# S5 prologue: the first block's modulation moved from VectorE to ScalarE, and the waits around the second set of chunk-map strips rearranged

A Trainium2 kernel in raw Bass, reviewed for correctness before it was run.

## The reference

~~~python
import math
import jax, jax.numpy as jnp
from jax import lax
import numpy as np
D_MODEL = 1024
BATCH = 1
SEQ = 256
DEPTH = 2
N_EVEN = (DEPTH + 1) // 2
N_ODD = DEPTH // 2
RMS_EPS = 1e-6
SSM_GROUP = 16
SSM_GROUPS = D_MODEL // SSM_GROUP
SSM_STATE = 64
SSM_CHUNK = 128
DT_MIN = 1e-3
DT_MAX = 1e-1
MLA_HEADS = 16
MLA_NOPE = 64
MLA_ROPE = 32
MLA_V = 64
MLA_QK = MLA_NOPE + MLA_ROPE
MLA_Q_RANK = 384
MLA_KV_RANK = 256
ROPE_THETA = 10000.0
Q_BLOCK = 128
FFN_DIM = 2816
N_EXPERTS = 8
TOP_K = 2
EXPERT_DIM = 1792
kernel_name = 'hybrid_s5_mla_moe_sandwich_adaln'
def rms_norm(x, g):
    xf = x.astype(jnp.float32)
    y = xf * lax.rsqrt(jnp.mean(xf * xf, axis=-1, keepdims=True) + RMS_EPS)
    return (y * g.astype(jnp.float32)).astype(x.dtype)
def modulate(h, shift, scale):
    return h * (1 + scale[:, None, :]) + shift[:, None, :]
def cmul(ar, ai, br, bi):
    return ar * br - ai * bi, ar * bi + ai * br
def s5_mixer(u, a_re, a_im, log_dt, b_re, b_im, c_re, c_im, d, w_glu):
    bsz, seq, _ = u.shape
    f32 = jnp.float32
    a_re = a_re.astype(f32)
    a_im = a_im.astype(f32)
    dt = jnp.exp(log_dt.astype(f32))[:, None]
    mag = jnp.exp(a_re * dt)
    ab_re, ab_im = mag * jnp.cos(a_im * dt), mag * jnp.sin(a_im * dt)
    den = a_re * a_re + a_im * a_im
    num_re, num_im = ab_re - 1.0, ab_im
    f_re = (num_re * a_re + num_im * a_im) / den
    f_im = (num_im * a_re - num_re * a_im) / den
    bb_re, bb_im = cmul(f_re[..., None], f_im[..., None], b_re.astype(f32), b_im.astype(f32))
    c_re = c_re.astype(f32)
    c_im = c_im.astype(f32)
    n_chunks = seq // SSM_CHUNK
    uf = u.astype(f32)
    u_chunks = uf.reshape(bsz, n_chunks, SSM_CHUNK, SSM_GROUPS, SSM_GROUP).transpose(1, 2, 0, 3, 4)
    a_el_re = jnp.broadcast_to(ab_re, (SSM_CHUNK, 1, SSM_GROUPS, SSM_STATE))
    a_el_im = jnp.broadcast_to(ab_im, (SSM_CHUNK, 1, SSM_GROUPS, SSM_STATE))
    def combine(e1, e2):
        a1r, a1i, b1r, b1i = e1
        a2r, a2i, b2r, b2i = e2
        ar, ai = cmul(a2r, a2i, a1r, a1i)
        br, bi = cmul(a2r, a2i, b1r, b1i)
        return ar, ai, br + b2r, bi + b2i
    def chunk_step(carry, u_c):
        h0r, h0i = carry
        bu_re = jnp.einsum('tbgh,gph->tbgp', u_c, bb_re)
        bu_im = jnp.einsum('tbgh,gph->tbgp', u_c, bb_im)
        acr, aci, hr, hi = lax.associative_scan(combine, (a_el_re, a_el_im, bu_re, bu_im), axis=0)
        pr, pi = cmul(acr, aci, h0r[None], h0i[None])
        hr = hr + pr
        hi = hi + pi
        y = jnp.einsum('tbgp,ghp->tbgh', hr, c_re) - jnp.einsum('tbgp,ghp->tbgh', hi, c_im)
        return (hr[-1], hi[-1]), y
    h_init = (jnp.zeros((bsz, SSM_GROUPS, SSM_STATE), f32), jnp.zeros((bsz, SSM_GROUPS, SSM_STATE), f32))
    _, ys = lax.scan(chunk_step, h_init, u_chunks)
    y = ys.transpose(2, 0, 1, 3, 4).reshape(bsz, seq, D_MODEL)
    y = (y + d.astype(f32) * uf).astype(u.dtype)
    z = jax.nn.gelu(y)
    gl = z @ w_glu
    return gl[..., :D_MODEL] * jax.nn.sigmoid(gl[..., D_MODEL:])
def rope(x, cos, sin):
    half = MLA_ROPE // 2
    xf = x.astype(jnp.float32)
    x1, x2 = xf[..., :half], xf[..., half:]
    return jnp.concatenate([x1 * cos - x2 * sin, x1 * sin + x2 * cos], axis=-1).astype(x.dtype)
def mla_mixer(h, positions, w_in, q_norm, kv_norm, w_uq, w_ukv, w_o):
    bsz, seq, _ = h.shape
    proj = h @ w_in
    cq = rms_norm(proj[..., :MLA_Q_RANK], q_norm)
    ckv = rms_norm(proj[..., MLA_Q_RANK:MLA_Q_RANK + MLA_KV_RANK], kv_norm)
    k_rope_in = proj[..., MLA_Q_RANK + MLA_KV_RANK:]
    q = (cq @ w_uq).reshape(bsz, seq, MLA_HEADS, MLA_QK)
    kv = (ckv @ w_ukv).reshape(bsz, seq, MLA_HEADS, MLA_NOPE + MLA_V)
    k_nope, v = kv[..., :MLA_NOPE], kv[..., MLA_NOPE:]
    half = MLA_ROPE // 2
    inv_freq = ROPE_THETA ** (-jnp.arange(half, dtype=jnp.float32) / half)
    ang = positions.astype(jnp.float32)[..., None, None] * inv_freq
    cos, sin = jnp.cos(ang), jnp.sin(ang)
    q = jnp.concatenate([q[..., :MLA_NOPE], rope(q[..., MLA_NOPE:], cos, sin)], axis=-1)
    k_rope = rope(k_rope_in[:, :, None, :], cos, sin)
    k = jnp.concatenate([k_nope, jnp.broadcast_to(k_rope, (bsz, seq, MLA_HEADS, MLA_ROPE))], axis=-1)
    n_blocks = seq // Q_BLOCK
    q_blocks = q.reshape(bsz, n_blocks, Q_BLOCK, MLA_HEADS, MLA_QK).transpose(1, 0, 2, 3, 4)
    key_idx = jnp.arange(seq)
    sm_scale = MLA_QK ** -0.5
    def attend(args):
        q_blk, blk = args
        q_idx = blk * Q_BLOCK + jnp.arange(Q_BLOCK)
        s = jnp.einsum('bqhd,bkhd->bhqk', q_blk, k, preferred_element_type=jnp.float32) * sm_scale
        s = jnp.where(key_idx[None, :] <= q_idx[:, None], s, -jnp.inf)
        p = jax.nn.softmax(s, axis=-1).astype(v.dtype)
        return jnp.einsum('bhqk,bkhd->bqhd', p, v)
    o = lax.map(attend, (q_blocks, jnp.arange(n_blocks)))
    o = o.transpose(1, 0, 2, 3, 4).reshape(bsz, seq, MLA_HEADS * MLA_V)
    return o @ w_o
def dense_swiglu(h, w_in, w_out):
    gu = h @ w_in
    return (jax.nn.silu(gu[..., :FFN_DIM]) * gu[..., FFN_DIM:]) @ w_out
def moe_swiglu(h, w_router, b_router, w_in, w_out):
    bsz, seq, d = h.shape
    t = h.reshape(-1, d)
    logits = (t @ w_router).astype(jnp.float32) + b_router.astype(jnp.float32)
    top_val, top_idx = lax.top_k(logits, TOP_K)
    top_w = jax.nn.softmax(top_val, axis=-1)
    comb = jnp.sum(jax.nn.one_hot(top_idx, N_EXPERTS, dtype=jnp.float32) * top_w[..., None], axis=1)
    out = jnp.zeros_like(t)
    for e in range(N_EXPERTS):
        gu = t @ w_in[e]
        y_e = (jax.nn.silu(gu[:, :EXPERT_DIM]) * gu[:, EXPERT_DIM:]) @ w_out[e]
        out = out + comb[:, e:e + 1].astype(t.dtype) * y_e
    return out.reshape(bsz, seq, d)
def setup_inputs(seed: int = 0) -> dict:
    key = jax.random.key(seed)
    ks = iter(jax.random.split(key, 32))
    f32 = jnp.float32
    def nrm(shape, scale):
        return jax.random.normal(next(ks), shape, f32) * scale
    x = nrm((BATCH, SEQ, D_MODEL), 1.0)
    c = nrm((BATCH, D_MODEL), 1.0)
    offset = jax.random.randint(next(ks), (BATCH, 1), 0, 4096, dtype=jnp.int32)
    positions = offset + jnp.arange(SEQ, dtype=jnp.int32)[None, :]
    norm_g = 1.0 + nrm((DEPTH, 4, D_MODEL), 0.01)
    w_ada = nrm((DEPTH, D_MODEL, 6 * D_MODEL), 0.5 * D_MODEL ** -0.5)
    b_ada = nrm((DEPTH, 6 * D_MODEL), 0.02)
    n_idx = jnp.arange(SSM_STATE, dtype=f32)
    ssm_a_re = -0.5 + nrm((N_EVEN, SSM_GROUPS, SSM_STATE), 0.01)
    ssm_a_im = math.pi * n_idx + nrm((N_EVEN, SSM_GROUPS, SSM_STATE), 0.01)
    ssm_log_dt = jax.random.uniform(next(ks), (N_EVEN, SSM_GROUPS), f32, math.log(DT_MIN), math.log(DT_MAX))
    ssm_b_re = nrm((N_EVEN, SSM_GROUPS, SSM_STATE, SSM_GROUP), (2 * SSM_GROUP) ** -0.5)
    ssm_b_im = nrm((N_EVEN, SSM_GROUPS, SSM_STATE, SSM_GROUP), (2 * SSM_GROUP) ** -0.5)
    ssm_c_re = nrm((N_EVEN, SSM_GROUPS, SSM_GROUP, SSM_STATE), (2 * SSM_STATE) ** -0.5)
    ssm_c_im = nrm((N_EVEN, SSM_GROUPS, SSM_GROUP, SSM_STATE), (2 * SSM_STATE) ** -0.5)
    ssm_d = nrm((N_EVEN, D_MODEL), 1.0)
    ssm_w_glu = nrm((N_EVEN, D_MODEL, 2 * D_MODEL), D_MODEL ** -0.5)
    ffn_w_in = nrm((N_EVEN, D_MODEL, 2 * FFN_DIM), D_MODEL ** -0.5)
    ffn_w_out = nrm((N_EVEN, FFN_DIM, D_MODEL), FFN_DIM ** -0.5)
    mla_w_in = nrm((N_ODD, D_MODEL, MLA_Q_RANK + MLA_KV_RANK + MLA_ROPE), D_MODEL ** -0.5)
    mla_q_norm = 1.0 + nrm((N_ODD, MLA_Q_RANK), 0.01)
    mla_kv_norm = 1.0 + nrm((N_ODD, MLA_KV_RANK), 0.01)
    mla_w_uq = nrm((N_ODD, MLA_Q_RANK, MLA_HEADS * MLA_QK), MLA_Q_RANK ** -0.5)
    mla_w_ukv = nrm((N_ODD, MLA_KV_RANK, MLA_HEADS * (MLA_NOPE + MLA_V)), MLA_KV_RANK ** -0.5)
    mla_w_o = nrm((N_ODD, MLA_HEADS * MLA_V, D_MODEL), (MLA_HEADS * MLA_V) ** -0.5)
    moe_w_router = nrm((N_ODD, D_MODEL, N_EXPERTS), D_MODEL ** -0.5)
    moe_b_router = nrm((N_ODD, N_EXPERTS), 0.01)
    moe_w_in = nrm((N_ODD, N_EXPERTS, D_MODEL, 2 * EXPERT_DIM), D_MODEL ** -0.5)
    moe_w_out = nrm((N_ODD, N_EXPERTS, EXPERT_DIM, D_MODEL), EXPERT_DIM ** -0.5)
    return {'x': x, 'c': c, 'positions': positions, 'norm_g': norm_g, 'w_ada': w_ada, 'b_ada': b_ada,
            'ssm_a_re': ssm_a_re, 'ssm_a_im': ssm_a_im, 'ssm_log_dt': ssm_log_dt,
            'ssm_b_re': ssm_b_re, 'ssm_b_im': ssm_b_im, 'ssm_c_re': ssm_c_re, 'ssm_c_im': ssm_c_im,
            'ssm_d': ssm_d, 'ssm_w_glu': ssm_w_glu, 'ffn_w_in': ffn_w_in, 'ffn_w_out': ffn_w_out,
            'mla_w_in': mla_w_in, 'mla_q_norm': mla_q_norm, 'mla_kv_norm': mla_kv_norm,
            'mla_w_uq': mla_w_uq, 'mla_w_ukv': mla_w_ukv, 'mla_w_o': mla_w_o,
            'moe_w_router': moe_w_router, 'moe_b_router': moe_b_router,
            'moe_w_in': moe_w_in, 'moe_w_out': moe_w_out}
def reference(x, c, positions, norm_g, w_ada, b_ada,
              ssm_a_re, ssm_a_im, ssm_log_dt, ssm_b_re, ssm_b_im, ssm_c_re, ssm_c_im,
              ssm_d, ssm_w_glu, ffn_w_in, ffn_w_out,
              mla_w_in, mla_q_norm, mla_kv_norm, mla_w_uq, mla_w_ukv, mla_w_o,
              moe_w_router, moe_b_router, moe_w_in, moe_w_out):
    c_act = jax.nn.silu(c)
    for i in range(DEPTH):
        j = i // 2
        mod = c_act @ w_ada[i] + b_ada[i]
        sh1, sc1, g1 = mod[:, :D_MODEL], mod[:, D_MODEL:2 * D_MODEL], mod[:, 2 * D_MODEL:3 * D_MODEL]
        sh2, sc2, g2 = mod[:, 3 * D_MODEL:4 * D_MODEL], mod[:, 4 * D_MODEL:5 * D_MODEL], mod[:, 5 * D_MODEL:]
        h = modulate(rms_norm(x, norm_g[i, 0]), sh1, sc1)
        if i % 2 == 0:
            h = s5_mixer(h, ssm_a_re[j], ssm_a_im[j], ssm_log_dt[j], ssm_b_re[j], ssm_b_im[j],
                         ssm_c_re[j], ssm_c_im[j], ssm_d[j], ssm_w_glu[j])
        else:
            h = mla_mixer(h, positions, mla_w_in[j], mla_q_norm[j], mla_kv_norm[j],
                          mla_w_uq[j], mla_w_ukv[j], mla_w_o[j])
        x = x + g1[:, None, :] * rms_norm(h, norm_g[i, 1])
        h = modulate(rms_norm(x, norm_g[i, 2]), sh2, sc2)
        if i % 2 == 0:
            h = dense_swiglu(h, ffn_w_in[j], ffn_w_out[j])
        else:
            h = moe_swiglu(h, moe_w_router[j], moe_b_router[j], moe_w_in[j], moe_w_out[j])
        x = x + g2[:, None, :] * rms_norm(h, norm_g[i, 3])
    return x
_drawn_inputs = setup_inputs
def setup_inputs(seed=0):
    import zlib
    import numpy as np
    out = dict(_drawn_inputs(seed))
    spreads = {}
    factors = {'norm_g': 3.461,
     'ssm_a_re': 8.0,
     'ssm_b_re': 2.941,
     'ssm_b_im': 3.047,
     'ssm_c_re': 4.09,
     'ssm_c_im': 3.07,
     'mla_q_norm': 8.0,
     'mla_kv_norm': 8.0,
     'moe_b_router': 12.352}
    for name, (base, spread) in spreads.items():
        noise = np.random.default_rng([zlib.crc32(name.encode()), seed]).standard_normal(out[name].shape)
        drawn = base * np.exp(spread * noise) if base else spread * noise
        out[name] = __import__('jax').numpy.asarray(drawn.astype(out[name].dtype))
    for name, factor in factors.items():
        out[name] = (out[name] * factor).astype(out[name].dtype)
    return out
~~~

## The kernel before

This version passed the check below.

Parts that the change does not touch are left out, as marked.

~~~python
import math
from contextlib import ExitStack
import numpy as np
import concourse.bass as bass
from concourse import mybir
F32, F32R, I32, U32 = mybir.dt.float32, mybir.dt.float32r, mybir.dt.int32, mybir.dt.uint32
ALU, ACT, AX = mybir.AluOpType, mybir.ActivationFunctionType, mybir.AxisListType
P = 128
D = 1024
DT = D // P
SEQ = 256
TT = SEQ // P
EPS = 1e-6
NG, GH, NS, L = 64, 16, 64, 8
NJ = SEQ // L
GI = NG // 2
Y_ORDER = (0, 1, 4, 5, 2, 3, 6, 7)
FFN, NE, ED, FB = 2816, 8, 1792, 256
FSTEPS, MSTEPS = FFN // FB, ED // FB
H, NOPE, ROPE, VD = 16, 64, 32, 64
QK = NOPE + ROPE
QR, KR = 384, 256
PROJ = QR + KR + ROPE
HALF = ROPE // 2
SCALE = QK ** -0.5
NEG = -1e30
RING = 6
UNIT = 2048
NSEC = 12
GATES = (2, 5, 8, 11)
# ... lines 31 to 34 left out
ROUND = float(1.5 * 2 ** 23)
PI_SAFE = 3.1415925
# ... lines 37 to 53 left out
STREAM = raw_stream()
V_GLU = 0
V_FFN = 8
V_MLA = V_FFN + 3 * FSTEPS
V_MOE = V_MLA + 12
V_ALL = V_MOE + 3 * MSTEPS * NE
RAW_OF_ADA = {n: r for r, (k, n) in enumerate(STREAM) if k == "ada"}
RAW_OF_W = {n: r for r, (k, n) in enumerate(STREAM) if k == "w"}
# ... lines 62 to 72 left out
def program(nc, x_in, c_in, pos_in, norm_g, w_ada, b_ada, a_re, a_im, log_dt, b_re, b_im, c_re, c_im, d_in,
# ... lines 74 to 76 left out
    with ctx:
        KB = 1024
        BASE = 16512
        def at(name, shape, kb, dtype=F32):
            return nc.alloc_sbuf_tensor_at(name, shape, dtype, offset=BASE + int(kb * KB))
        def sem(name):
            return ctx.enter_context(nc.semaphore(name))
        def scratch(name, shape):
            return nc.dram_tensor(name, shape, F32, kind="Internal").ap()
        RAW = at("raw", [P, RING, UNIT], 0)
        HI = at("w_hi", [P, RING, UNIT], 48, F32R)
        LO = at("w_lo", [P, RING, UNIT], 96, F32R)
        RTC = [at("s5_in_map_re", [P, GI, P], 48), at("s5_in_map_im", [P, GI, P], 96)]
        G = at("s5_g", [P, 2, GI, NJ], 56)
        M = at("s5_chunk_map", [P, NG, P], 64)
        S = at("s5_state", [P, 2, GI, NJ], 104)
        O = at("s5_out_map", [P, 2, GI, L + 1, GH], 112)
        TAB = at("s5_phase", [P, 2, GI, NJ], 148)
        XN0 = at("xn0", [P, TT, D], 156)
        U = at("s5_u", [P, NG, NJ], 156)
        RTMP = at("s5_rtmp", [P, 2, 512], 164)
        R8T = at("s5_r8", [P, GI, NJ], 168)
        TMP = at("s5_tmp", [P, GI, NJ], 172)
        STRIPS = [at("s5_strip_a", [P, 2, 4, P], 180), at("s5_strip_b", [P, 2, 4, P], 176)]
        RBLKS = [at("s5_rblk_a", [P, 2, 4, L, GH], 180), at("s5_rblk_b", [P, 2, 4, L, GH], 143)]
        BB = at("s5_bb", [P, 2, GI, GH], 184)
        UT = at("u_t", [P, DT, L, NJ], 188)
        SHIFT = at("s5_shift", [P, 2, 3 * GH], 179)
        TURN = at("s5_turns", [P, 3, 8, GI], 112)
        YR = at("s5_y", [P, DT, L, NJ], 148)
        YT = at("y_t", [P, DT, SEQ], 56)
        BN = at("b_nat", [P, 2, GI, GH], 116)
        CN = at("c_nat", [P, 2, 4, 2, NS], 120)
        CT = at("c_t", [P, 2, GI, GH], 172)
        PW = at("a_pow", [P, 2, GI, L + 1], 176)
        PWR = at("a_pow_rev", [P, 2, GI, L], 132.5)
        SM = at("s5_small", [P, 36, GI], 134.5)
        ROWS = at("param_rows", [96, P], 139)
        AROWS = at("a_rows", [96, 2, NS], 139.5)
        LDT = at("ldt_rows", [96, 2], 140)
        AT = at("a_t", [P, 96], 140.5)
        X = at("x", [P, TT, D], 144)
        TOK = at("tok", [P, TT, D], 152)
        AH = at("act_hi", [P, DT, SEQ], 160, F32R)
        AL = at("act_lo", [P, DT, SEQ], 168, F32R)
        H32 = at("act_f32", [P, DT, SEQ], 176)
        JUNK = at("junk", [P, 2, D], 176)
        JUNK0 = at("junk0", [P, 2, D], 188)
        RES = at("res_tmp", [P, 4, 512], 176)
        SG = at("glu_sig", [P, 2, TT, FB], 184)
        GTH = at("gt_hi", [P, 4, SEQ], 184, F32R)
        GTL = at("gt_lo", [P, 4, SEQ], 188, F32R)
        FS = at("ffn_silu", [P, 4, SEQ], 176)
        FP = at("ffn_prod", [P, 4, SEQ], 180)
        GROW = at("gate_row", [P, D], 192)
        WIDE = at("ada_wide", [P, 2, 256], 196)
        MROW = at("mod_rows", [4, 2, 256], 198)
        BROW = at("bias_rows", [4, 2, 256], 200)
        NROW = at("norm_rows", [4, 2, 256], 202)
        Q = at("q_tok", [P, TT, H, QK], 144)
        PR = at("mla_proj", [P, TT, PROJ], 152)
        CQH = at("cq_hi", [P, 5, SEQ], 160, F32R)
        CQL = at("cq_lo", [P, 5, SEQ], 165, F32R)
        KF = at("k_tok", [P, TT, H, QK], 176)
        VV = at("v_tok", [P, TT, H, VD], 188)
        OTH = at("o_hi", [P, DT, SEQ], 160, F32R)
        OTL = at("o_lo", [P, DT, SEQ], 168, F32R)
        QKT = at("qk_t", [QK, 2, 2, SEQ], 156)
        PB = at("probs", [P, 2, 384], 196)
        PTB = at("probs_t", [P, 2, 384], 199)
        RTM = at("rope_tmp", [P, 4, H, HALF], 199)
        C32 = at("cq_f32", [P, 5, SEQ], 176)
        ROT = at("rope_ang", [P, 8, TT, HALF], 196)
        XEH = at("xe_hi", [P, 2, DT, P], 160, F32R)
        XEL = at("xe_lo", [P, 2, DT, P], 168, F32R)
        ONE = at("one_hot", [P, 2, TT, P], 176)
        HOT = at("hot_cols", [P, 2, 2, TT], 178)
        YACC = at("y_acc", [P, TT, D], 184)
        YSB = at("y_e", [P, D], 192)
        XE32 = at("xe_f32", [P, DT, P], 192)
        EGH = at("e_hi", [P, 2, 2, P], 196, F32R)
        EGL = at("e_lo", [P, 2, 2, P], 198, F32R)
        ESI = at("e_silu", [P, 2, FB], 200)
        EPR = at("e_prod", [P, 2, FB], 202)
        TRI = at("tri", [P, P], 196)
        ONES = at("ones", [P, P], 196.5)
        WR = at("w_router_sb", [P, DT, NE], 197)
        LGT = at("lg_t", [NE, SEQ], 197.5)
        BRT = at("b_router_sb", [P, NE], 198.5)
        VG = at("v_gate_up", [P, 2, DT, 2, FB], 0)
        VDN = at("v_down", [P, 2, 2, D], 32)
        VX = at("v_x", [P, DT, P], 160)
        VY = at("v_y", [P, D], 164)
        VT = at("v_prod_t", [P, 2, 2, P], 168)
        VC = at("v_cols", [P, 2, TT], 170)
        VH = at("v_one_hot", [P, 2, TT, P], 176)
        kc = 204
        IDENT = at("ident", [P, P], kc)
        VEC = at("vec_t", [P, 88], kc + .5)
        MOD = at("mod_t", [P, NSEC, DT], kc + .875)
        CS = at("rope_cs", [P, 2, TT, HALF], kc + 1.25)
        ST = at("stats", [P, 32], kc + 1.5)
        CB = at("c_bcast", [P, DT, 32], kc + 1.625)
        MASK = at("mask", [P, SEQ], kc + 1.625)
        PT = at("one_hot_t", [P, SEQ], kc + 1.625)
        IOTA = at("iota", [P, P], kc + 2.625)
        IOTI = nc.alloc_sbuf_tensor_at("iota_i", [P, P], I32, offset=BASE + int(142 * KB))
        PS = ctx.enter_context(nc.psum_tensor("ps", [P, 8, 512], F32))
        LG = at("logits", [P, TT, NE], 200)
        M8 = at("top8", [P, TT, 8], 200.125)
        I8 = nc.alloc_sbuf_tensor_at("top8_idx", [P, TT, 8], U32, offset=BASE + int(200.25 * KB))
        IF = at("top_idx_f", [P, TT, 2], 200.375)
        WT = at("top_w", [P, 4, TT], 200.5)
        SEL = at("sel", [P, 2, TT, NE], 200.625)
        COMB = at("comb", [P, TT, NE], 200.875)
        MSK = at("chosen", [P, TT, NE], 201)
        SLOT = at("slot_of", [P, TT, NE], kc + 3.125)
        COMBP = at("comb_keep", [P, TT, NE], kc + 3.125 + 0.0625)
        POSI = nc.alloc_sbuf_tensor_at("pos_i", [P, TT], I32, offset=BASE + int((kc + 3.125 + 0.125) * KB))
        POSF = at("pos_f", [P, TT], kc + 3.125 + .15625)
        EPSC = at("eps_c", [P, 1], kc + 3.125 + .1875)
        WSL = at("slot_w", [P, 1], kc + 3.125 + .28125)
        CNT = nc.alloc_sbuf_tensor_at("expert_counts", [P, 16], I32, offset=BASE + int((kc + 3.125 + .3125) * KB))
        INVF = at("inv_freq", [P, HALF], kc + 3.125 + .21875)
# ... lines 201 to 211 left out
        vec_ps, vec_ok, ldt_ok, at_ps, ct_ps, ct_ok, cact_ok, cb_ok = sems(
            "vec_ps vec_ok ldt_ok at_ps ct_ps ct_ok cact_ok cb_ok")
        wide_ok, mrow_ok, mod_ps, mod_ok, gate_in, mask_ok = sems("wide_ok mrow_ok mod_ps mod_ok gate_in mask_ok")
        dch, ach, pch = sems("dve_chain act_chain pool_chain")
        dt_ok, tre_ok, ang_ok, fun_ok, bb_ok, shift_ok = sems("dt_ok tre_ok ang_ok fun_ok bb_ok shift_ok")
        rblk_ok, rt_ps, rt_ok, o_ok, strip_ps, strip_ok, m_zero, tab_ok = sems(
            "rblk_ok rt_ps rt_ok o_ok strip_ps strip_ok m_zero tab_ok")
        m_in = [sem(f"m_in{i}") for i in range(2)]
        n_ss, n_rt, n_tok, n_ps, n_f32, n_hi, n_lo = sems("n_ss n_rt n_tok n_ps n_f32 n_hi n_lo")
        u_ps, u_ok, v_ps, s_ok, y_ps, yr_ok, yt_ok, zh_ok, zl_ok = sems(
            "u_ps u_ok v_ps s_ok y_ps yr_ok yt_ok zh_ok zl_ok")
# ... lines 223 to 311 left out
        def map_slot(g):
            return g // GI * 16 + g // 16 % 2 * GI + g % 16
        def m_blocks(eng, part, rows):
            eng.wait_ge(m_zero, 4)
            eng.wait_ge(strip_ok, 2 * part + 2)
            for i in rows:
                for c4 in range(4):
                    p0 = 32 * c4 + GH * (c4 % 2)
                    eng.dma_start(M[GH * i:GH * (i + 1), 32 * part + c4:32 * part + 32:4, GH * i:P],
                                  STRIPS[part][p0:p0 + GH, :, :, 0:(L - i) * GH].rearrange("p x b n -> p (x b) n")).then_inc(m_in[part], 16)
        @block.sync
        def _(sp):
# ... lines 324 to 331 left out
            def load(slot, n):
# ... lines 333 to 335 left out
                for g in range(dims.get("g", 1)):
                    part = (dst[:, :, g, :], src[:, :, g, :]) if "g" in dims else (dst, src)
                    sp.dma_start(*part).then_inc(raw_in[slot], 16)
            looped = 6 * MSTEPS - 1
            for r, (kind, n) in enumerate(STREAM[:RAW_OF_W[V_MOE + looped]]):
# ... lines 341 to 385 left out
        def wait_section_free(eng, s):
            if s in GATES:
                eng.wait_ge(gate_out[GATES.index(s)], 16)
            else:
                eng.wait_ge(mod_ok, sum(1 for i in range(s + 1) if i not in GATES))
        @block.gpsimd
        def _(pool):
# ... lines 393 to 461 left out
        def _(pe):
# ... lines 463 to 486 left out
            def ada(n):
# ... lines 488 to 491 left out
                if kk == 0 and s >= 2 and s not in (6, 7):
                    old = s - 2
                    pe.wait_ge(wide_ok, old + 1)
                    if old not in GATES:
                        pe.wait_ge(mod_ok, sum(1 for i in range(old + 1) if i not in GATES))
                for k in range(2):
                    for c4 in range(4):
# ... lines 499 to 518 left out
            def norm(m, src):
                pe.wait_ge(n_tok, TT * (m + 1))
                for r in range(4):
                    if r >= 2:
                        pe.wait_ge(n_f32, DT * m + 2 * (r - 1))
                    for dt in (2 * r, 2 * r + 1):
                        for tt in range(TT):
                            last = tr(PS[:, 6 + r % 2, (dt % 2) * SEQ + tt * P:(dt % 2) * SEQ + (tt + 1) * P],
                                      src[:, tt, dt * P:(dt + 1) * P], IDENT[:, :])
                    last.then_inc(n_ps, 1)
            def norm_0():
                pe.wait_ge(n_tok, TT)
                pe.wait_ge(ct_ok, 2)
                for dt in range(DT):
                    for tt in range(TT):
                        last = tr(PS[:, dt // 2, (dt % 2) * SEQ + tt * P:(dt % 2) * SEQ + (tt + 1) * P],
                                  XN0[:, tt, dt * P:(dt + 1) * P], IDENT[:, :])
                    if dt % 2:
                        last.then_inc(n_ps, 1)
            def shuffle_inputs():
                pe.wait_ge(n_f32, DT)
                pe.wait_ge(shift_ok, 1)
                for a in range(2):
                    for b in range(2):
                        for r in range(4):
                            for c4 in range(4):
                                last = mm(PS[32 * c4:32 * c4 + 32, r, a * SEQ:(a + 1) * SEQ].rearrange("p (d j) -> p d j", d=DT),
                                          SHIFT[32 * r:32 * r + 32, a, GH - GH * b:3 * GH - GH * b],
                                          UT[32 * r:32 * r + 32, :, 2 * c4 + b, :], start=b == 0, stop=b == 1)
                last.then_inc(u_ps, 1)
            def state_inputs(hf):
                for gi in range(16 * hf, 16 * hf + 16):
                    for c in range(2):
                        for g2 in range(2):
                            last = mm(PS[g2 * NS:(g2 + 1) * NS, 2 * c + hf, (gi % 16) * NJ:(gi % 16 + 1) * NJ],
                                      RTC[c][:, gi, g2 * NS:(g2 + 1) * NS], U[:, g2 * GI + gi, :], start=True, stop=True)
                last.then_inc(v_ps, 1)
            def strips(part):
                pe.wait_ge(o_ok, (4, 9)[part])
                if part:
                    pe.wait_ge(strip_ok, 2)
                for gq in range(4):
                    for c in range(2):
                        for g2 in range(2):
                            for c4 in range(4):
                                gi = 16 * part + 4 * gq + c4
                                half = slice(g2 * NS, (g2 + 1) * NS)
                                last = mm(PS[32 * c4:32 * c4 + 32, 6 + g2, gq * P:(gq + 1) * P],
                                          BB[half, c, gi - gi % 2:gi - gi % 2 + 2, :].rearrange("p g h -> p (g h)"),
                                          O[half, c, gi, 0:L, :].rearrange("p t h -> p (t h)"), start=c == 0, stop=c == 1)
                last.then_inc(strip_ps, 1)
            def y_tile(g):
                dt, gg = divmod(g, 8)
                c4 = gg // 2
                cols = PS[32 * c4:32 * c4 + 32, dt // 2, dt % 2 * SEQ:(dt % 2 + 1) * SEQ]
                return cols.rearrange("p (t a h) -> p a t h", t=L, a=2)[:, gg % 2, :, :]
            def outputs(hf):
                pe.wait_ge(s_ok, 2 * hf + 1)
                pe.wait_ge(m_zero, 4)
                for q in (hf, hf + 2):
                    for c4 in range(4):
                        mm(PS[32 * c4:32 * c4 + 32, q, :].rearrange("p (a n) -> p a n", a=16), M[96:P, 0, 0:32],
                           M[96:P, 0:16, 0:32], start=True, stop=False)
                pe.wait_ge(m_in[hf], 16 * 32)
                dts = (2 * hf, 2 * hf + 1)
                for dt in dts:
                    for a in range(2):
                        for g2 in range(2):
# ... lines 587 to 798 left out
            norm(3, TOK)
            pe.wait_ge(n_f32, 4 * DT)
            pe.wait_ge(rc_in, 32)
            for kt in range(DT):
# ... lines 803 to 946 left out
        def _(act):
# ... lines 948 to 972 left out
            af(SM[:, 18, :], SM[:, 1, :], ACT.Exp)
            af(SM[:, 19, :], SM[:, 1, :], ACT.Tanh, scale=0.5)
            af(SM[:, 20, :], SM[:, 1, :], ACT.Exp, scale=float(L)).then_inc(fun_ok, 1)
            act.wait_ge(vec_ok, 1)
            af(ST[:, 24:32], VEC[:, 72:80], ACT.Silu).then_inc(cact_ok, 1)
# ... lines 978 to 981 left out
            def norm_stats(m, src, junk):
# ... lines 983 to 987 left out
                act.wait_ge(n_ss, m + 1)
                af(ST[:, 6:8], ST[:, 0:2], ACT.Sqrt, bias=EPSC[:, :], scale=1.0 / D).then_inc(n_rt, 1)
            def zero_map(k):
                af(M[:, 16 * k:16 * k + 16, :], IDENT[:, :].unsqueeze(1).broadcast_to([P, 16, P]), cp, scale=0.0).then_inc(m_zero, 1)
            act.wait_ge(ident_ok, 1)
            zero_map(0)
            zero_map(1)
            act.wait_ge(x_ld, 16)
            act.wait_ge(iota_ok, 1)
            norm_stats(0, XN0, JUNK0)
            def wide(s):
                act.wait_ge(ada_used, 4 * (s + 1))
                if s >= 2:
                    act.wait_ge(row_in[s % 2], 16 * (s // 2))
                af(WIDE[:, s % 2, :], PS[:, (4 if s < 6 else 6) + s % 2, 0:256], cp).then_inc(wide_ok, 1)
                act.wait_ge(wide_ok, s + 1)
                if s >= 2:
                    wait_section_free(act, s - 2)
                act.dma_start(MROW[:, s % 2, :], WIDE[0:P:32, s % 2, :]).then_inc(row_in[s % 2], 16)
            def rt_copy(n):
                act.wait_ge(rt_ps, n + 1)
                af(RTC[n % 2][:, 4 * (n // 2):4 * (n // 2) + 4, :].rearrange("p g s -> p (g s)"), PS[:, 6 + n % 2, :], cp)\
                    .then_inc(rt_ok, 1)
            def norm_hi(m):
                for dt in range(DT):
                    act.wait_ge(n_f32, DT * m + dt + 1)
                    af(AH[:, dt, :], H32[:, dt, :], cp).then_inc(n_hi, 1)
            def strip_copies(part):
                act.wait_ge(strip_ps, part + 1)
                for g2 in range(2):
                    af(STRIPS[part][:, g2, :, :].rearrange("p a n -> p (a n)"), PS[:, 6 + g2, :], cp).then_inc(strip_ok, 1)
            def gelus(n):
                dt = Y_ORDER[2 * n]
                act.wait_ge(yt_ok, 2 * n + 2)
                link_(af(H32[:, dt:dt + 2, :], YT[:, dt:dt + 2, :], ACT.Gelu_apprx_tanh))
                af(AH[:, dt:dt + 2, :], H32[:, dt:dt + 2, :], cp).then_inc(zh_ok, 1)
            for n in range(16):
                rt_copy(n)
                if n == 1:
                    for c in range(2):
                        act.wait_ge(ct_ps, c + 1)
                        af(CT[:, c, :, :].rearrange("p g h -> p (g h)"), PS[:, c, :], cp).then_inc(ct_ok, 1)
                if n == 3:
                    zero_map(2)
                if n == 5:
                    wide(0)
                if n == 7:
                    zero_map(3)
                if n == 9:
                    wide(1)
                if n == 11:
                    act.wait_ge(u_ps, 1)
                    for r in range(4):
                        af(U[:, :, :].rearrange("p (d g) j -> p g d j", g=8)[:, 2 * r:2 * r + 2, :, :],
                           PS[:, r, :].rearrange("p (a d j) -> p a d j", a=2, d=DT), cp).then_inc(u_ok, 1)
            wide(2)
            wide(3)
            strip_copies(0)
            m_blocks(act, 0, range(1, L, 2))
            wide(4)
            strip_copies(1)
            m_blocks(act, 1, range(1, L, 2))
            wide(5)
            act.wait_ge(v_ps, 2)
            split_to(1)
            af(ST[:, 20:21], EPSC[:, :], ACT.Gelu_apprx_tanh)
            for n in range(4):
                gelus(n)
            split_to(2)
            act.dma_start(X[:, :, :], x_in[0].rearrange("(t p) n -> p t n", p=P)).then_inc(x_ld, 16)
            split_to(6)
            for n in range(4):
                for tt in range(TT):
                    act.wait_ge(*((glu_mm, n + 1) if tt == 0 else (unit_used, 2 * n + 2)))
                    if n >= 2:
                        act.wait_ge(glu_ok, TT * (n - 1))
                    af(SG[:, n % 2, tt, :], PS[:, 2 * (n % 2) + tt, FB:], ACT.Sigmoid).then_inc(sig_ok, 1)
                split_to(min(8 + 2 * n, V_FFN + 4))
            split_to(V_FFN + 4)
            def sqrt_ahead(n):
                af(ST[:, 20 + n:21 + n], EPSC[:, :], ACT.Sqrt)
            def residual_stats(n, pieces):
# ... lines 1070 to 1072 left out
                act.wait_ge(r_sum, n + 1)
                af(ST[:, 16:18], ST[:, 14:16], ACT.Sqrt, bias=EPSC[:, :], scale=1.0 / D).then_inc(r_rt, 1)
            sqrt_ahead(1)
            act.wait_ge(glu_ok, 8)
# ... lines 1077 to 1116 left out
            act.wait_ge(p_sb, 1)
            af(ST[:, 4:6], ST[:, 0:2], ACT.Sqrt, bias=EPSC[:, :], scale=1.0 / QR)
            af(ST[:, 6:8], ST[:, 2:4], ACT.Sqrt, bias=EPSC[:, :], scale=1.0 / KR).then_inc(p_rt, 1)
            for i in range(5):
                act.wait_ge(p_f32, i + 1)
# ... lines 1122 to 1138 left out
            for i in range(H + 3):
# ... lines 1140 to 1145 left out
                if 0 <= h < H:
                    b = h % 2
                    act.wait_ge(s_max, h + 1)
                    for tt in range(TT):
                        pr = PB[:, b, 0:P] if tt == 0 else PB[:, b, P:]
                        last = af(pr, pr, ACT.Exp, bias=ST[:, 4 + 2 * b + tt:5 + 2 * b + tt], scale=SCALE,
                                  accum_out=ST[:, 8 + 2 * b + tt:9 + 2 * b + tt])
                    last.then_inc(e_ok, 1)
# ... lines 1154 to 1173 left out
            def gather_columns(e, b, r, first=False):
# ... lines 1175 to 1177 left out
                for q in range(4):
                    scale, shift = MOD[:, 10, 4 * r + q:4 * r + q + 1], MOD[:, 9, 4 * r + q:4 * r + q + 1]
                    af(XE32[:, 4 * r + q, :], PS[:, 7, q * P:(q + 1) * P], ACT.Identity, bias=shift, scale=scale)\
                        .then_inc(g_f32, 1)
                act.wait_ge(g_f32, e * DT + 4 * r + 4)
                af(XEH[:, b, 4 * r:4 * r + 4, :].rearrange("p a s -> p (a s)"),
                   XE32[:, 4 * r:4 * r + 4, :].rearrange("p a s -> p (a s)"), cp).then_inc(g_hi, 1)
            def weighted_rows(e, b, first, last_expert):
# ... lines 1186 to 1190 left out
                af(YSB[:, :], PS[:, 2 * b:2 * b + 2, :].rearrange("p a n -> p (a n)"), cp,
                   scale=WSL[:, 0:1]).then_inc(ysb_ok, 1)
            def slot_rows(e, first):
                act.wait_ge(pt1_ps, e + 1)
# ... lines 1195 to 1259 left out
        def _(dve):
            chain = [0]
            v_ = nc.vector
            def link_(ins):
                link(dve, dch, chain, ins)
            tt_, ts_, stt = v_.tensor_tensor, v_.tensor_scalar, v_.scalar_tensor_tensor
            done = [0]
            def split_to(v_end):
# ... lines 1268 to 1282 left out
            def reduce_angle(r, x, k, quarter):
                link_(ts_(k, x, INV_2PI, quarter, ALU.mult, ALU.add))
                link_(ts_(k, k, ROUND, None, ALU.add))
                link_(ts_(k, k, -ROUND, None, ALU.add))
                link_(stt(out=r, in0=k, scalar=-TWO_PI_1, in1=x, op0=ALU.mult, op1=ALU.add))
                link_(stt(out=r, in0=k, scalar=-TWO_PI_2, in1=r, op0=ALU.mult, op1=ALU.add))
                link_(stt(out=r, in0=k, scalar=-TWO_PI_3, in1=r, op0=ALU.mult, op1=ALU.add))
                if quarter:
                    link_(ts_(r, r, math.pi / 2, None, ALU.add))
                return ts_(r, r, PI_SAFE, -PI_SAFE, ALU.min, ALU.max)
            def sm(i, n=1):
                return SM[:, i, :] if n == 1 else SM[:, i:i + n, :]
# ... lines 1295 to 1309 left out
            for i, f in enumerate((1.0, 0.5, float(L), 1.0, float(L))):
                last = ts_(sm(8 + i), sm(2), f, None, ALU.mult)
            link_(last)
            link_(reduce_angle(sm(3, 3), sm(8, 3), sm(26, 3), 0.0))
            reduce_angle(sm(6, 2), sm(11, 2), sm(26, 2), 0.25).then_inc(ang_ok, 1)
            for k in range(4):
                last = ts_(TURN[:, 0, k, :], sm(2), float(2 * L << k), None, ALU.mult)
            link_(last)
            link_(reduce_angle(TURN[:, 1, 0:4, :], TURN[:, 0, 0:4, :], TURN[:, 2, 0:4, :], 0.0))
# ... lines 1319 to 1326 left out
            tt_(ai, sm(18), sm(13), ALU.mult)
            link_(ts_(sm(25), sm(18), 1.0, None, ALU.add))
            tt_(sm(25), sm(19), sm(25), ALU.mult)
            link_(tt_(sm(26), sm(14), sm(14), ALU.mult))
# ... lines 1331 to 1382 left out
            def mod_columns(s):
# ... lines 1384 to 1388 left out
                if kind in (1, 4):
                    w = VEC[:, (4 * l + (0 if kind == 1 else 2)) * DT:(4 * l + (0 if kind == 1 else 2) + 1) * DT]
                    stt(out=MOD[:, s, :], in0=src, scalar=1.0, in1=w, op0=ALU.add, op1=ALU.mult).then_inc(mod_ok, 1)
                else:
                    v_.tensor_copy(MOD[:, s, :], src).then_inc(mod_ok, 1)
            def norm_rows(m, src, dst):
                dve.wait_ge(n_rt, m + 1)
                link_(v_.reciprocal(ST[:, 8:10], ST[:, 6:8]))
                for tt in range(TT):
                    ts_(dst[:, tt, :], src[:, tt, :], ST[:, 8 + tt:9 + tt], None, ALU.mult).then_inc(n_tok, 1)
            def columns(m, dt):
                s = 6 * (m // 2) + 3 * (m % 2)
                return MOD[:, s + 1, dt:dt + 1], MOD[:, s, dt:dt + 1]
            def norm_columns(m, split=True):
                dve.wait_ge(mod_ok, 2 * (m + 1))
                for dt in range(DT):
                    dve.wait_ge(n_ps, 4 * m + dt // 2 + 1)
                    a, b = columns(m, dt)
                    ts_(H32[:, dt, :], PS[:, 6 + (dt // 2) % 2, (dt % 2) * SEQ:(dt % 2 + 1) * SEQ], a, b, ALU.mult, ALU.add)\
                        .then_inc(n_f32, 1)
                    if split and dt >= 2:
                        norm_lo(m, dt - 2)
                if split:
                    norm_lo(m, DT - 2)
                    norm_lo(m, DT - 1)
            def norm_lo(m, dt):
                dve.wait_ge(n_hi, DT * (m - 1) + dt + 1)
                tt_(AL[:, dt, :], H32[:, dt, :], AH[:, dt, :].bitcast(F32), ALU.subtract).then_inc(n_lo, 1)
            def o_part(q):
                if q is None:
                    lags, sh, g = slice(L, L + 1), [P, GI, 1, GH], slice(0, GI)
                else:
                    lags, sh, g = slice(0, L), [P, 4, L, GH], slice(4 * q, 4 * q + 4)
                cr, ci = [CT[:, c, g, :].unsqueeze(2).broadcast_to(sh) for c in range(2)]
                pr, pi = [PW[:, c, g, lags].unsqueeze(3).broadcast_to(sh) for c in range(2)]
                dst = [O[:, c, g, lags, :] for c in range(2)]
                t0, t1 = [RTMP[:, c, :].rearrange("p (g t h) -> p g t h", g=sh[1], t=sh[2]) for c in range(2)]
                tt_(dst[0], cr, pr, ALU.mult)
                tt_(dst[1], ci, pr, ALU.mult)
                tt_(t0, ci, pi, ALU.mult)
                link_(tt_(t1, cr, pi, ALU.mult))
                tt_(dst[0], dst[0], t0, ALU.subtract)
                return stt(out=dst[1], in0=dst[1], scalar=-1.0, in1=t1, op0=ALU.mult, op1=ALU.subtract)
            r_block(0)
            norm_rows(0, XN0, XN0)
            for r in range(1, 6):
                r_block(r)
            mod_rows(0)
            mod_rows(1)
            mod_columns(0)
            mod_columns(1)
            dve.wait_ge(mod_ok, 2)
            for dt in range(DT):
                dve.wait_ge(n_ps, dt // 2 + 1)
                a, b = columns(0, dt)
                src = PS[:, dt // 2, (dt % 2) * SEQ:(dt % 2 + 1) * SEQ].rearrange("p (j t) -> p t j", t=L)
                ts_(UT[:, dt, :, :], src, a, b, ALU.mult, ALU.add).then_inc(n_f32, 1)
            for r in range(6, 8):
                r_block(r)
            dve.wait_ge(rblk_ok, 16)
            v_.memset(TAB[:, 0, :, 0:1], 1.0)
            link_(v_.memset(TAB[:, 1, :, 0:1], 0.0))
            dve.wait_ge(fun_ok, 3)
            for k in range(5):
                m = 1 << k
                z = [TURN[:, 0, 3 + k, :], TURN[:, 0, k - 1, :]] if k else [sm(17), sm(15)]
                y = [a.unsqueeze(2).broadcast_to([P, GI, m]) for a in z]
                link_(cmul([TAB[:, c, :, m:2 * m] for c in range(2)], [TAB[:, c, :, 0:m] for c in range(2)], y, tmp(m)))
            v_.memset(R8T[:, :, 0:1], 0.0)
            v_.tensor_copy(R8T[:, :, 1:], sm(20).unsqueeze(2).broadcast_to([P, GI, NJ - 1])).then_inc(tab_ok, 1)
            dve.wait_ge(tab_ok, 1)
            dve.wait_ge(ct_ok, 2)
            dve.wait_ge(rt_ps, 16)
            for n, q in enumerate([*range(GI // 4), None]):
                o_part(q).then_inc(o_ok, 1)
                dve.wait_ge(o_ok, n + 1)
                if n == 4:
                    mod_rows(2)
                    mod_rows(3)
                if n == 5:
                    mod_columns(3)
            flat = lambda a: a.rearrange("p g j -> p (g j)")
            dve.wait_ge(v_ps, 2)
            link_(v_.memset(S[:, :, :, 0:1], 0.0))
            for hf in range(2):
                g = slice(16 * hf, 16 * hf + 16)
# ... lines 1475 to 1496 left out
            def skip_term(hf):
# ... lines 1498 to 1500 left out
                for k, q in enumerate((hf, hf + 2)):
                    dve.wait_ge(yr_ok, 2 * hf + k + 1)
                    for dt in (2 * q, 2 * q + 1):
                        stt(out=YT[:, dt, :].rearrange("p (j t) -> p t j", t=L), in0=UT[:, dt, :, :], scalar=VEC[:, 64 + dt:65 + dt],
                            in1=YR[:, dt, :, :], op0=ALU.mult, op1=ALU.add).then_inc(yt_ok, 1)
            def z_lo(n):
# ... lines 1507 to 1574 left out
            for tt in range(TT):
                last = ts_(ROT[:, 0, tt, :], INVF[:, :], POSF[:, tt:tt + 1], None, ALU.mult)
            link_(last)
            link_(reduce_angle(ROT[:, 2, :, :], ROT[:, 0, :, :], ROT[:, 1, :, :], 0.0))
# ... lines 1579 to 1581 left out
            for tt in range(TT):
                q, kv = PR[:, tt, 0:QR], PR[:, tt, QR:QR + KR]
                ts_(q, q, ST[:, 8 + tt:9 + tt], None, ALU.mult)
                ts_(kv, kv, ST[:, 10 + tt:11 + tt], None, ALU.mult).then_inc(p_nrm, 1)
            for i in range(5):
                dve.wait_ge(p_ps, min(i - i % 2 + 2, 5))
                ts_(C32[:, i, :], PS[:, (6, 7, 5)[i // 2], (i % 2) * SEQ:(i % 2 + 1) * SEQ], VEC[:, 80 + i:81 + i], None,
                    ALU.mult).then_inc(p_f32, 1)
            for i in range(5):
# ... lines 1591 to 1627 left out
            for i in range(H + 3):
                h = i - 2
                if 0 <= h < H:
                    b = h % 2
                    dve.wait_ge(e_ok, h + 1)
                    link_(v_.reciprocal(ST[:, 16 + 2 * b:18 + 2 * b], ST[:, 8 + 2 * b:10 + 2 * b]))
                    ts_(PB[:, b, 0:P], PB[:, b, 0:P], ST[:, 16 + 2 * b:17 + 2 * b], None, ALU.mult)
                    ts_(PB[:, b, P:], PB[:, b, P:], ST[:, 17 + 2 * b:18 + 2 * b], None, ALU.mult).then_inc(pn_ok, 1)
                h = i - 1
                if 0 <= h < H:
# ... lines 1638 to 1641 left out
                    for tt in range(TT):
                        c0, c1 = (0, P) if tt == 0 else (P, 3 * P)
                        last = v_.tensor_tensor_reduce(
                            out=PB[:, b, c0:c1], in0=PS[:, 2 + b, c0:c1], in1=MASK[:, P if tt == 0 else 0:],
                            scale=1.0, scalar=3 * NEG, op0=ALU.add, op1=ALU.max, accum_out=ST[:, 12 + 2 * b + tt:13 + 2 * b + tt])
                    link_(last)
                    ts_(ST[:, 4 + 2 * b:6 + 2 * b], ST[:, 12 + 2 * b:14 + 2 * b], -SCALE, None, ALU.mult).then_inc(s_max, 1)
                h = i - 3
                if h >= 0 and h % 2:
# ... lines 1651 to 1653 left out
            def one_hot(e, b, first=False):
# ... lines 1655 to 1661 left out
                for tt in range(TT):
                    last = ts_(ONE[:, b, tt, :], IOTA[:, :], HOT[:, b, 0, tt:tt + 1], None, ALU.is_equal)
                last.then_inc(hot_ok, 1)
            split_to(V_MOE + 2)
# ... lines 1666 to 1683 left out
            dve.wait_ge(te_ok, 1)
            link_(ts_(WT[:, 2, :], WT[:, 1, :], 1.0, None, ALU.add))
            link_(v_.reciprocal(WT[:, 2, :], WT[:, 2, :]))
            link_(tt_(WT[:, 3, :], WT[:, 1, :], WT[:, 2, :], ALU.mult))
            for tt in range(TT):
                for i in range(2):
                    last = ts_(SEL[:, i, tt, :], IOTA[:, 0:NE], IF[:, tt, i:i + 1], None, ALU.is_equal)
            link_(last)
            tt_(MSK[:, :, :], SEL[:, 0, :, :], SEL[:, 1, :, :], ALU.add).then_inc(msk_ok, 1)
            for tt in range(TT):
                last = ts_(COMB[:, tt, :], SEL[:, 0, tt, :], WT[:, 2, tt:tt + 1], None, ALU.mult)
            link_(last)
            for tt in range(TT):
                last = stt(out=COMBP[:, tt, :], in0=SEL[:, 1, tt, :], scalar=WT[:, 3, tt:tt + 1], in1=COMB[:, tt, :],
                           op0=ALU.mult, op1=ALU.add)
            link_(last)
            link_(ts_(SEL[:, 0, :, :], MSK[:, :, :], -1e4, 1e4, ALU.mult, ALU.add))
            dve.wait_ge(pos_ps, 1)
            link_(tt_(SLOT[:, :, :], SEL[:, 0, :, :], PS[:, 4, 0:TT * NE].rearrange("p (t e) -> p t e", t=TT), ALU.add))
# ... lines 1703 to 1761 left out
            def second_pass(e, k):
                for tt in range(TT):
                    ts_(VC[:, 0, tt:tt + 1], SLOT[:, tt, bass.ds(e, 1)], -float(P), None, ALU.add)
                    last = v_.tensor_copy(VC[:, 1, tt:tt + 1], COMBP[:, tt, bass.ds(e, 1)])
                last.then_inc(v_hot, 1)
                dve.wait_ge(v_hot, k * 3 + 1)
                for tt in range(TT):
                    last = ts_(VH[:, 0, tt, :], IOTA[:, :], VC[:, 0, tt:tt + 1], None, ALU.is_equal)
                last.then_inc(v_hot, 1)
                dve.wait_ge(v_hot, k * 3 + 2)
                for tt in range(TT):
                    last = ts_(VH[:, 1, tt, :], VH[:, 0, tt, :], VC[:, 1, tt:tt + 1], None, ALU.mult)
                last.then_inc(v_hot, 1)
                dve.wait_ge(v_gps, k + 1)
                v_.tensor_copy(PT[:, :], PS[:, 5, 0:SEQ])
                for dt in range(DT):
                    a, b = columns(3, dt)
                    last = ts_(VX[:, dt, :], PS[:, 6 + dt // 4, (dt % 4) * P:(dt % 4 + 1) * P], a, b, ALU.mult, ALU.add)
                last.then_inc(v_x, 1)
                for s in range(MSTEPS):
# ... lines 1782 to 1794 left out
_NAMES = ["x", "c", "positions", "norm_g", "w_ada", "b_ada", "ssm_a_re", "ssm_a_im", "ssm_log_dt", "ssm_b_re",
          "ssm_b_im", "ssm_c_re", "ssm_c_im", "ssm_d", "ssm_w_glu", "ffn_w_in", "ffn_w_out", "mla_w_in", "mla_q_norm",
          "mla_kv_norm", "mla_w_uq", "mla_w_ukv", "mla_w_o", "moe_w_router", "moe_b_router", "moe_w_in", "moe_w_out"]
_KEEP = ("x", "c", "positions", "norm_g", "w_ada", "b_ada")
def kernel(**inputs):
# ... lines 1800 to 1803 left out
    for name in _NAMES:
# ... lines 1805 to 1808 left out
        args.append(nc.dram_tensor(f"in_{name}", a.shape, mybir.dt.from_np(a.dtype), kind="ExternalInput").ap())
    args.append(nc.dram_tensor("out_0", (1, SEQ, D), F32, kind="ExternalOutput").ap())
# ... lines 1811 to 1814 left out
~~~

## The change

The change shortens the VectorE critical path in the S5 setup. The eight modulate steps that turn the transposed first norm (PSUM banks 0 to 3) into `UT` now run on ScalarE as Identity activations with per-partition scale and bias, just before ScalarE's own wait on `u_ps`. VectorE goes straight on to the last two `r_block` calls and the phase table. TensorE also starts the second `strips` once the eight lag blocks it reads are done, and ScalarE takes over the wait for the ninth `o_part` before it overwrites the power table.

~~~diff
--- before.py
+++ after.py
@@ -553,9 +553,9 @@
                             last = mm(PS[g2 * NS:(g2 + 1) * NS, 2 * c + hf, (gi % 16) * NJ:(gi % 16 + 1) * NJ],
                                       RTC[c][:, gi, g2 * NS:(g2 + 1) * NS], U[:, g2 * GI + gi, :], start=True, stop=True)
                 last.then_inc(v_ps, 1)
             def strips(part):
-                pe.wait_ge(o_ok, (4, 9)[part])
+                pe.wait_ge(o_ok, (4, 8)[part])
                 if part:
                     pe.wait_ge(strip_ok, 2)
                 for gq in range(4):
                     for c in range(2):
@@ -1013,8 +1013,10 @@
                     act.wait_ge(n_f32, DT * m + dt + 1)
                     af(AH[:, dt, :], H32[:, dt, :], cp).then_inc(n_hi, 1)
             def strip_copies(part):
                 act.wait_ge(strip_ps, part + 1)
+                if part:
+                    act.wait_ge(o_ok, 9)
                 for g2 in range(2):
                     af(STRIPS[part][:, g2, :, :].rearrange("p a n -> p (a n)"), PS[:, 6 + g2, :], cp).then_inc(strip_ok, 1)
             def gelus(n):
                 dt = Y_ORDER[2 * n]
@@ -1035,8 +1037,13 @@
                     zero_map(3)
                 if n == 9:
                     wide(1)
                 if n == 11:
+                    act.wait_ge(mod_ok, 2)
+                    for dt in range(DT):
+                        act.wait_ge(n_ps, dt // 2 + 1)
+                        af(UT[:, dt, :, :], PS[:, dt // 2, (dt % 2) * SEQ:(dt % 2 + 1) * SEQ].rearrange("p (j t) -> p t j", t=L),
+                           ACT.Identity, bias=MOD[:, 0, dt:dt + 1], scale=MOD[:, 1, dt:dt + 1]).then_inc(n_f32, 1)
                     act.wait_ge(u_ps, 1)
                     for r in range(4):
                         af(U[:, :, :].rearrange("p (d g) j -> p g d j", g=8)[:, 2 * r:2 * r + 2, :, :],
                            PS[:, r, :].rearrange("p (a d j) -> p a d j", a=2, d=DT), cp).then_inc(u_ok, 1)
@@ -1436,14 +1443,8 @@
             mod_rows(0)
             mod_rows(1)
             mod_columns(0)
             mod_columns(1)
-            dve.wait_ge(mod_ok, 2)
-            for dt in range(DT):
-                dve.wait_ge(n_ps, dt // 2 + 1)
-                a, b = columns(0, dt)
-                src = PS[:, dt // 2, (dt % 2) * SEQ:(dt % 2 + 1) * SEQ].rearrange("p (j t) -> p t j", t=L)
-                ts_(UT[:, dt, :, :], src, a, b, ALU.mult, ALU.add).then_inc(n_f32, 1)
             for r in range(6, 8):
                 r_block(r)
             dve.wait_ge(rblk_ok, 16)
             v_.memset(TAB[:, 0, :, 0:1], 1.0)
~~~

## The check

The check is the build for the chip, then a run in the instruction-level simulator with its race detector on. The run must end, and the outputs must be finite and agree with the reference within bounds. The ways it can end:

A. it passes
B. a data race: two accesses to the same memory (SBUF, PSUM or DRAM) that nothing orders, a PSUM bank conflict among them
C. a semaphore race: a wait that different increments can meet, or an increment or clear that is not ordered with a wait and can change what the wait sees
D. deadlock or hang: instructions wait on each other for ever, whether the build finds the cycle, the simulator stops, or the run times out
E. NaN or inf turns up in an output or on the way
F. wrong values: finite, but they differ from the reference by more than the check allows
G. a read of memory that was never written or still holds another tile's data, or an access out of bounds
H. the build refuses the kernel: no space, an operand or instruction that the hardware rules do not allow, or a check of the builder such as low-precision accumulation
I. the chip stops the program with an error

## The review, before the run

**`UT` handoff.** The writer is now ScalarE.
- Inputs: `act.wait_ge(mod_ok, 2)` covers both MOD sections. Only VectorE increments `mod_ok`, for section 0 and then section 1. `n_ps >= dt // 2 + 1` covers each bank. `columns(0, dt)` returned (MOD 1, MOD 0), which matches `scale=MOD[:, 1, ..]`, `bias=MOD[:, 0, ..]`.
- Readers: `shuffle_inputs` waits `n_f32 >= 8`, and ScalarE now makes those eight increments. VectorE's later read in `skip_term` was a same-engine dependency and is now cross-engine. It is ordered by ScalarE -> `n_f32` -> PE -> `v_ps` -> `dve.wait_ge(v_ps, 2)`.
- Earlier owner of 188..196 KB: `JUNK0`, written by ScalarE in `norm_stats(0)`. ScalarE waited on `n_ss` after it. Safe.

**PSUM banks 0 to 3.** ScalarE reads a bank only after PE has finished it. PE overwrites these banks in `shuffle_inputs` after `n_f32 >= 8`. VectorE's `mod_columns(0)` and `(1)` are finished by then. The next, `mod_columns(3)`, follows `rt_ps >= 16`, which needs ScalarE past this block.

**`n_f32` now has two incrementing engines.** ScalarE takes it from 0 to 8 and VectorE takes it from 8 upward in `norm_columns(1)`. VectorE's first later increment follows `n_ps >= 5`. PE produces that after its `n_f32 >= 8` wait in program order, so the two sets cannot mix.

**Deadlock.** The old ScalarE stream already stopped at n == 11 on `u_ps`, which depended on VectorE's `UT`, `mod_ps` and `norm_0`. The new waits need the same events. `wide(0)` and `wide(1)` come earlier, at n == 5 and 9. `rt_copy(11)` needs `r_block(5)`, which precedes `mod_rows(0)` on VectorE. `r_block(6)` and `r_block(7)` lose a dependency and gain none.

**VectorE running ahead.** Without the eight modulate steps it may write TAB (148..156), R8T (168..172) and RTMP (164..168) earlier. None overlaps XN0 (156..164). O (112..148) is written only after `rt_ps >= 16`, so the R blocks have been consumed. `norm_columns(1)` still waits `mod_ok >= 4`.

**`strips(1)` at `o_ok >= 8`.** It reads `O[half, c, gi, 0:L, :]` for gi 16..31, filled by q = 4..7, so eight increments suffice. The ninth `o_part` writes only lag 8: 64 bytes in each 576-byte row, next to the 512 bytes PE reads. The bytes interleave but are disjoint. A checker using bounding ranges would object, but one that follows bytes would not. PE reads lag 8 only in `outputs`, after `s_ok`, which VectorE raises after its own `o_ok >= 9` wait.

**`STRIPS[1]` (176..180) over PW (176..178.25).** The ninth `o_part` still reads PW, and the old PE wait protected it. The new `act.wait_ge(o_ok, 9)` stands before the copies. The last `stt` carries the increment, behind the PW reads in the same queue. SHIFT (179) is consumed before `u_ps`, which ScalarE has waited on. `m_blocks(…, 1, …)` waits `strip_ok >= 4`, so it inherits the order.

**Banks 6 and 7 for `strips(1)`.** `strip_ok >= 2` still holds PE until part 0 is copied. VectorE's ninth `o_part` reads no PSUM. ScalarE's wait for nine adds no cycle, since `strip_ps >= 2` used to imply it.

**Operands and numerics.** Identity with `[P,1]` scale and bias from MOD on a PSUM source already occurs in `gather_columns`. The strided PSUM view is the one VectorE used. The fused scale-and-add stays fp32, so differences are at rounding level.

The place that deserves the least trust is the overlap of `strips(1)` with the ninth `o_part` inside O. After it comes the shared `n_f32`.

A 87%, B 5%, C 3%, D 2%, E 0.5%, F 1%, G 0.5%, H 0.7%, I 0.3%
Forecast: A.

## The result

The version passed the check. It also gave the right result on a Trainium2 chip.

## An earlier try

An earlier version of this change failed with a data race:

~~~text
RaceCondition: Single-core race (core 0)
WRITE(s5_strip_b_65) without proper synchronization with prior op READ(a_pow_77) which is DVE instruction #241, but this WRITE is only synchronized with DVE instructions through #239.
Prior Instruction I-9534 : DVE TensorTensor out=[dt.float32@s5_out_map_57_set+4736:[[9216, 128], [144, 32], [1, 16]]] in=[dt.float32@c_t_76_set+512:[[1024, 128], [1, 512]], dt.float32@a_pow_77_set+8:[[576, 128], [9, 32], [0, 16]]] op=AluOpType.mult 
Current Instruction I-7408 : ACT Activation wait:S[strip_ps]>=2 out=[dt.float32@s5_strip_b_65_set:[[1024, 128], [1, 512]]] in=[dt.float32@ps_set+3072:[[4096, 128], [1, 512]], 0, 1, 0] func=ActivationFunctionType.Copy  update:S[strip_ok]++1
~~~

From that version to this one:

~~~diff
--- before.py
+++ after.py
@@ -1008,18 +1008,20 @@
                 act.wait_ge(rt_ps, n + 1)
                 af(RTC[n % 2][:, 4 * (n // 2):4 * (n // 2) + 4, :].rearrange("p g s -> p (g s)"), PS[:, 6 + n % 2, :], cp)\
                     .then_inc(rt_ok, 1)
             def norm_hi(m):
                 for dt in range(DT):
                     act.wait_ge(n_f32, DT * m + dt + 1)
                     af(AH[:, dt, :], H32[:, dt, :], cp).then_inc(n_hi, 1)
             def strip_copies(part):
                 act.wait_ge(strip_ps, part + 1)
+                if part:
+                    act.wait_ge(o_ok, 9)
                 for g2 in range(2):
                     af(STRIPS[part][:, g2, :, :].rearrange("p a n -> p (a n)"), PS[:, 6 + g2, :], cp).then_inc(strip_ok, 1)
             def gelus(n):
                 dt = Y_ORDER[2 * n]
                 act.wait_ge(yt_ok, 2 * n + 2)
                 link_(af(H32[:, dt:dt + 2, :], YT[:, dt:dt + 2, :], ACT.Gelu_apprx_tanh))
                 af(AH[:, dt:dt + 2, :], H32[:, dt:dt + 2, :], cp).then_inc(zh_ok, 1)
             for n in range(16):
                 rt_copy(n)
~~~

## Which parts matter

Each of these was run through the same check:

- the change without its part at lines 557 to 557 (from `pe.wait_ge(o_ok, (4, 9)[part])`) of the kernel before: passed the check
- the change without its part at lines 1039 to 1039 (from `act.wait_ge(u_ps, 1)`) of the kernel before: deadlocked ("DeadlockException: Deadlock detected! / simulate(): machine quiescent with 25 timeline(s) still parked — deadlock: /   core 0 I-1260: parked on SemWait { wait: SyncWait { sync_type: semaphore, id: 136, ant_name: Some("mrow_ok"), wait_mode: sem_ge_imm, wait_value: Some(3), wait_reg: None }, receive_overhead_ns: 8 }")
- the change without its part at lines 1440 to 1445 (from `dve.wait_ge(mod_ok, 2)`) of the kernel before: failed with a data race ("PsumBankConflict: PSUM bank conflict (core 0): DVE READ(ps) and the earlier Activation READ(ps) both use PSUM bank 0, partitions 0-31, and nothing orders them: the earlier instruction is Activation instruction #40 and engine DVE is only synchronized with Activation instructions through #36. Two engines may not access one 2048-byte PSUM bank within the same 32-partition quadrant at the same time, reads included and whether or not their bytes overlap (here partitions 0-127 on Activation and 0-127 on DVE): the bank is one single-ported RAM per partition and")

## Why

The change does two separate things: it moves the `UT` modulation to ScalarE, and it splits the order that the ninth `o_part` needs between two engines. The final version passed the check and gave the right result on the chip. The earlier try and the partial runs show which lines carry it.

**STRIPS[1] over PW.** `PW` occupies 176 to 178.25 KB and `STRIPS[1]` 176 to 180 KB. The ninth `o_part` (`q is None`) still reads `PW` at lag 8. Before the change, `pe.wait_ge(o_ok, (4, 9)[part])` held PE until that call was done, and `strip_ps` passed the order on to ScalarE. At 8 that order is lost.

The earlier try had the 8 without a replacement, and it raced. Its ScalarE write reads `ps_set+3072`, which is 6 × 512, so it is bank 6: the `g2 = 0` copy. Its VectorE op writes `s5_out_map` at element 4736 = 32·9·16 + 8·16, component 1 at lag 8. That is `tt_(dst[1], ci, pr, ALU.mult)` of the ninth call.

The added `act.wait_ge(o_ok, 9)` puts the wait on the engine that does the overwriting, and the race is gone. The run that kept PE's wait at 9 also passed, so lowering the wait is optional for correctness.

**O shared by PE and VectorE.** `strips(1)` reads `O[half, c, gi, 0:L, :]` for gi 16 to 31, which eight calls have filled. In `O` the ninth writes only `slice(L, L + 1)`. In each 576-byte row that is 64 bytes beside the 512 that PE reads. The ranges interleave but no byte is shared, and the detector accepted it. A wait of 7 would leave the block for q = 7 unordered (not run).

**Banks 0 to 3.** Only ScalarE now reads the transposes of `norm_0`. Each read follows `act.wait_ge(n_ps, dt // 2 + 1)`, and PE refills the banks after `pe.wait_ge(n_f32, DT)`. Leaving VectorE's old loop in place gave a `PsumBankConflict` on bank 0 between two reads. So the deletion is needed for order, not merely to avoid repeated work.

**`n_f32` as a release of `shuffle_inputs`.** `shuffle_inputs` waits for eight increments before it raises `u_ps`. ScalarE's copies to `U` at n == 11 wait for `u_ps`, and the rest of ScalarE's loop and `wide(2)` come after them. With VectorE's loop removed and ScalarE's block left out, the printed increments left are those of `norm_columns`, whose waits start at `n_ps` of 5 for m = 1, past the four that `norm_0` raises, and the run deadlocked. The message prints one of 25 parked timelines, a wait for `mrow_ok` at 3. How that wait hangs on the chain is in lines left out.

**Place in ScalarE's program.** `wide(0)` and `wide(1)` stand at n == 5 and n == 9, before the block at n == 11 that waits `mod_ok >= 2`. A block placed ahead of `wide(1)` would wait for a modulation row that ScalarE itself had not yet sent (not run).

**Values and later reads.** `columns(0, dt)` gives MOD 1 as factor and MOD 0 as addend, as `scale` and `bias` do now. Swapping them would give wrong values (not run). VectorE's `skip_term` now reads `UT` across engines. The chain is `n_f32`, then PE, then `v_ps`, then `dve.wait_ge(v_ps, 2)`.

The evidence does not settle whether the change saves time. No run removes `act.wait_ge(mod_ok, 2)` or tests the shared `n_f32` count on its own.

## On a chip

Nothing printed from the simulator shows that ScalarE's active table set holds Identity: the Trainium skill's page "ScalarE: Activation LUTs" says that a missing function writes wrong values without a fault, but lists identity among the fillers of every set and says that the back end places the loads. The run reported on a Trainium2 chip gave the right result, which closes this for that run. Nothing shown gives its timing there.

## The review in hindsight

The review was right. The step that decided it was following `PW` after PE's wait had been lowered: "The ninth `o_part` still reads PW, and the old PE wait protected it." It then found the replacement, `act.wait_ge(o_ok, 9)`, ahead of the copies. The earlier try, which lacked that line, raced at exactly this overlap.

Its reading of `O` as interleaved but disjoint was confirmed by the pass, and its note on byte-following against bounding ranges was the right doubt to hold. It ranked that overlap as least trusted, whereas the earlier try fell at `STRIPS[1]` over `PW`; since the review had already closed that place with a line of code, the ranking cost nothing.

The sections on the `UT` handoff and on `n_f32` named the eight increments whose loss deadlocked one partial run. The bank conflict came from keeping VectorE's old reads beside ScalarE's, a pairing that the change does not contain and that the review did not have to treat.

## What to carry to other kernels

When a semaphore wait is lowered, list everything the old value protected, including overlaid buffers on engines that inherited the order through a later semaphore, and put the missing wait on the engine that does the overwriting. When work moves to another engine, move its increments with it and delete the old copy: one partial run deadlocked for want of the increments, and another raised a bank conflict between two reads. The Trainium skill's PSUM page counts reads by two engines at once on one bank and quadrant as a collision, so a duplicated reader on another engine that nothing orders is not harmless.
